# A change to a kernel

A Trainium2 kernel in Tile for eight cores. Each change is traced through the code before it is run; then its result is given, and at the end why.

## The inputs

From the reference program:

~~~python
D_MODEL = 1024
BATCH = 1
SEQ = 1024
DEPTH = 1
GRID_W = 64
CTX_LEN = 256
D_HYENA = D_MODEL // 2
SHORT_CONV = 3
FILTER_BANDS = 16
FILTER_EMB = 1 + 2 * FILTER_BANDS
FILTER_ORDER = 64
DECAY_TARGET = 1e-2
FAST_DECAY_PCT = 0.3
SLOW_DECAY_PCT = 1.5
HEAD_DIM = 64
D_ATTN = D_MODEL // 2
N_HEADS = D_ATTN // HEAD_DIM
N_KV_HEADS = N_HEADS // 4
GQA_GROUP = N_HEADS // N_KV_HEADS
D_KV = N_KV_HEADS * HEAD_DIM
WINDOW = 128
BLOCK = 128
NB_SIDE = WINDOW // BLOCK
KEYS_PER_BLOCK = (2 * NB_SIDE + 1) * BLOCK
ROPE_BASE = 10000.0
NEG_INF = -1e30
N_BRANCHES = 2
IN_SPLITS = (3 * D_HYENA, 3 * D_HYENA + D_ATTN, 3 * D_HYENA + D_ATTN + D_KV, 3 * D_HYENA + D_ATTN + 2 * D_KV)
IN_COLS = IN_SPLITS[-1] + N_BRANCHES * D_MODEL
N_GROUPS = 4
EXPERTS_PER_GROUP = 4
N_EXPERTS = N_GROUPS * EXPERTS_PER_GROUP
TOP_K = 2
D_EXPERT = D_MODEL // 4
LN_EPS = 1e-5
DEEPNORM_ALPHA = (2.0 * DEPTH) ** 0.25
DEEPNORM_BETA = (8.0 * DEPTH) ** -0.25
~~~

The reference program's inputs, by name, type and shape, before any split over the cores:

~~~text
x: bfloat16 [1, 1024, 1024]
c: bfloat16 [1, 1024]
ctx: bfloat16 [1, 256, 1024]
c_ctx: bfloat16 [1024]
ada_w: bfloat16 [1, 1024, 6144]
ada_b: bfloat16 [1, 6144]
w_in: bfloat16 [1, 1024, 4352]
hy_conv_w: bfloat16 [1, 3, 1, 1536]
hy_conv_b: bfloat16 [1, 1536]
hy_w1: bfloat16 [1, 33, 64]
hy_b1: bfloat16 [1, 64]
hy_w2: bfloat16 [1, 64, 64]
hy_b2: bfloat16 [1, 64]
hy_w3: bfloat16 [1, 64, 64]
hy_b3: bfloat16 [1, 64]
hy_w4: bfloat16 [1, 64, 1024]
hy_freq: bfloat16 [1, 64]
hy_bias: bfloat16 [1, 512]
attn_sinks: bfloat16 [1, 8]
w_branch_hy: bfloat16 [1, 512, 1024]
w_branch_attn: bfloat16 [1, 512, 1024]
w_out: bfloat16 [1, 1024, 1024]
ln1_g: bfloat16 [1, 1024]
ln1_b: bfloat16 [1, 1024]
w_group: bfloat16 [1, 1024, 4]
b_group: bfloat16 [1, 4]
w_router: bfloat16 [1, 1024, 16]
b_router: bfloat16 [1, 16]
w_gate_e: bfloat16 [1, 16, 1024, 256]
w_up_e: bfloat16 [1, 16, 1024, 256]
w_down_e: bfloat16 [1, 16, 256, 1024]
ln2_g: bfloat16 [1, 1024]
ln2_b: bfloat16 [1, 1024]
~~~

## The kernel

This version passes the check below. Parts that the changes do not touch are left out, as marked.

~~~python
import math
import ml_dtypes
import numpy as np
import concourse.bass as bass
from concourse import mybir
F32 = mybir.dt.float32
BF = mybir.dt.bfloat16
ACT = mybir.ActivationFunctionType
ALU = mybir.AluOpType
AX = mybir.AxisListType
GROUPS = [list(range(8))]
ALPHA = 2.0 ** 0.25
EPS = 1e-5
L = 1024
NEG = -1e30
def _tables():
    bf = ml_dtypes.bfloat16
    t = {}
    i = np.arange(L, dtype=np.float64)
    ang = np.pi * np.outer(2 * i + 1, 2 * i + 1) / 4096.0
    t["ctab"] = np.cos(ang).astype(bf)
    phi = np.pi * (i + 0.5) / 2048.0
# ... lines 23 to 38 left out
    col = np.tile(np.arange(64), 16)
    ra = np.concatenate([row[:, None] * inv, col[:, None] * inv], -1)
    ra = np.tile(np.repeat(ra.T, 2, axis=0), (2, 1))
# ... lines 42 to 52 left out
    t["cst"] = cst.astype(bf)
    cst2 = np.zeros((128, 4, 128), np.float32)
    cst2[:, 0] = np.arange(1, 129)[None]
    cst2[:, 1] = np.where(q <= k, 1.0, 0.0)
    al = np.float32(ALPHA).astype(bf).astype(np.float64)
    cst2[:, 2] = np.eye(128) * al
    cst2[:, 3] = np.eye(128) * (ALPHA - al)
    t["cst2"] = cst2.astype(bf)
    t["idf"] = np.eye(128, dtype=np.float32)
    return t
def input_shard_spec():
    a = ("core_a", "core_b", "hbm")
    return {
        "x": (None, a, None),
        "ctx": (None, a, None),
        "w_gate_e": (None, a, None, None),
        "w_up_e": (None, a, None, None),
        "w_down_e": (None, a, None, None),
    }
def kernel(tc, ins, outs):
# ... lines 73 to 75 left out
    V, S, G, PE, SY = nc.vector, nc.scalar, nc.gpsimd, nc.tensor, nc.sync
    def gather(out, in_, stream, pattern="R p f -> S p R f", **kw):
        with tc.collective(replica_groups=GROUPS, shared_outs=[out], sems=1, stream=stream) as cc:
            inc = cc.remote_dma_broadcast_einops(out, in_, remote_sem=cc.sems[0], **(kw or {"repeat": pattern}))
            cc.wait_inc(cc.sems[0], inc, acquire=[out])
    with tc.sbuf_pool(name="cpool", bufs=1) as cp, tc.sbuf_pool(name="work", bufs=2) as wp, \
            tc.psum_pool(name="ps", bufs=4) as pp, tc.tile_pool(name="dr", bufs=1, space=bass.MemoryType.DRAM) as dp:
        def sb(shape, dt=BF, name=None, tag=None):
            return cp.tile(shape, dt, name=name, tag=tag or name)
        def bank(dt=F32):
            return pp.tile([128, 512 if dt == F32 else 1024], dt, name="bank", tag="bank")
        adaw = ins["ada_w"][0].rearrange("(p k) n -> p k n", k=8)
        xs = sb([128, 1024], BF, "xs")
        S.dma_start(out=xs[:], in_=ins["x"][0])
        cs = sb([32, 1024], BF, "cs", "s2")
        S.dma_start(out=cs[:], in_=ins["ctx"][0])
# ... lines 92 to 99 left out
        S.dma_start(out=cst[:], in_=tab["cst"][:])
# ... lines 101 to 118 left out
        cols = [(wA[:, :, 0:64], pid * 64 + 1024), (wA[:, :, 64:128], pid * 64),
                (wB[:, :, 0:64], pid * 64 + 512), (wB[:, :, 64:128], kv + 2176),
                (wQ[:, :, 0:64], pid * 64 + 1536), (wQ[:, :, 64:128], kv + 2048)]
        for dst, off in cols[0:2]:
            SY.dma_start(out=dst, in_=win[:, :, bass.ds(off, 64)])
        def warm(n):
            pw = bank()
            for _ in range(n):
                PE.matmul(pw[:], ident, cst[:, 1:5, :].rearrange("p a b -> p (a b)"), start=True, stop=True)
        onesb = sb([128, 128], BF, "onesb")
        V.memset(onesb[:], 1.0)
        onef = sb([1, 128], F32, "onef")
        V.memset(onef[:], 1.0)
        mhalf = sb([128, 1], F32, "mhalf")
        V.memset(mhalf[:], -0.5)
        w1f = sb([97, 128], F32, "w1f")
        V.memset(w1f[:], 0.0)
        w2f = sb([128, 2, 128], F32, "w2f")
        V.memset(w2f[:], 0.0)
        upA = sb([128, 1026], BF, "upA", "s9")
        up1 = sb([64, 1026], BF, "up1", "s8")
        for t in (upA, up1):
            V.memset(t[:, 0:1], 0.0)
            V.memset(t[:, 1025:1026], 0.0)
        def stats(srcs, n=128):
            st = wp.tile([128, 2, 6], F32, name="bnst", tag="bnst")
            for j in range(2):
                V.bn_stats(out=st[0:n, j, :], in_=srcs[j])
            mv = wp.tile([128, 2], F32, name="bnmv", tag="bnmv")
            V.bn_aggr(out=mv[0:n], in_=st[0:n])
            rs = wp.tile([128, 1], F32, name="bnrs", tag="bnrs")
            V.tensor_scalar(out=rs[0:n], in0=mv[0:n, 1:2], scalar1=EPS, scalar2=None, op0=ALU.add)
            G.tensor_tensor(out=rs[0:n], in0=rs[0:n], in1=mhalf[0:n], op=ALU.pow)
            return mv, rs
        def halves(t, n=128):
            return [t[0:n, 0:512], t[0:n, 512:1024]]
        with tc.manual_schedule(engines={mybir.EngineType.PE, mybir.EngineType.DVE, mybir.EngineType.Activation, mybir.EngineType.SP}):
            mine = sb([128, 8, 160], BF, "mine")
            xh = sb([128, 1024], BF, "xh", "s0")
            ch = sb([32, 1024], BF, "ch", "s1")
            sc = sb([128, 8, 2], BF, "sc")
            evs = [sb([128, 8, 640], BF, f"ev{j}", f"big{j}") for j in range(2)]
            mv, rs = stats(halves(xs))
            mvc, rsc = stats(halves(cs, 32), 32)
            V.tensor_scalar(out=xh[:], in0=xs[:], scalar1=mv[:, 0:1], scalar2=rs[:], op0=ALU.subtract, op1=ALU.mult)
            V.tensor_scalar(out=ch[:], in0=cs[:], scalar1=mvc[0:32, 0:1], scalar2=rsc[0:32], op0=ALU.subtract, op1=ALU.mult)
            S.activation(sc[:], cin[:], ACT.Silu)
            pt = bank(BF)
# ... lines 167 to 171 left out
            V.tensor_copy(mine[:, 0:4, 0:128], pt[:, 0:512].rearrange("p (k t) -> p k t", k=4))
            S.copy(mine[:, 4:8, 0:128], pt[:, 512:1024].rearrange("p (k t) -> p k t", k=4))
            V.tensor_copy(mine[:, :, 128:160], pc[:, 0:256].rearrange("p (k t) -> p k t", k=8))
            for j in range(2):
                gather(evs[j][:], mine[:, 4 * j:4 * j + 4, :].rearrange("p k t -> p (k t)"), "x" if j == 0 else "y")
            cwr = sb([4, 3, 64], BF, "cwr")
            V.memset(cwr[0:1, 0, 0:1], 0.0)
            SY.dma_start(out=cwr[0:3], in_=ins["hy_conv_w"][0, :, 0, :].rearrange("t (j c) -> t j c", j=3)[:, :, bass.ds(pid * 64, 64)])
            SY.dma_start(out=cwr[3:4], in_=ins["hy_conv_b"][:].rearrange("o (j c) -> o j c", j=3)[:, :, bass.ds(pid * 64, 64)])
            for dst, off in cols[2:6]:
                SY.dma_start(out=dst, in_=win[:, :, bass.ds(off, 64)])
            decay = sb([128, 8, 64], F32, "decay", "s4")
            SY.dma_start(out=decay[:], in_=tab["decay"][:, bass.ds(pid * 64, 64)].rearrange("(k p) c -> p k c", p=128))
# ... lines 185 to 188 left out
            for h in range(2):
                SY.dma_start(out=ctab[h][:], in_=tab["ctab"][:].rearrange("(k p) n -> p k n", p=128)[:, :, 512 * h:512 * h + 512])
            rope = sb([128, 2, 1024], BF, "rope", "x1")
            SY.dma_start(out=rope[:], in_=tab["rope"][:])
            tw = sb([128, 8, 2], F32, "tw")
# ... lines 194 to 200 left out
            SY.dma_start(out=adaB[:], in_=adaw[:, :, bass.ds(pid * 512 + 2048, 512)])
            cst2 = sb([128, 4, 128], BF, "cst2")
            SY.dma_start(out=cst2[:], in_=tab["cst2"][:])
            idf = sb([128, 128], F32, "idf")
            SY.dma_start(out=idf[:], in_=tab["idf"][:])
# ... lines 206 to 210 left out
            SY.dma_start(out=brb[:, 4:20], in_=ins["b_router"][:])
            wed = sb([128, 2, 2, 1024], BF, "wed")
            for e in range(2):
                SY.dma_start(out=wed[:, e], in_=ins["w_down_e"][0, e].rearrange("(k p) n -> p k n", p=128))
            pa = bank()
            for j in range(2):
                for k in range(8):
                    PE.matmul(pa[:, 2 * j:2 * j + 2], adaA[:, k, 128 * j:128 * j + 128], sc[:, k, :], start=(k == 0), stop=False)
                PE.matmul(pa[:, 2 * j:2 * j + 2], adab[:, 128 * j:128 * j + 128], onesb[0:1, 0:2], start=False, stop=True)
            mA = sb([128, 4], F32, "mA")
            V.tensor_copy(mA[:], pa[:, 0:4])
# ... lines 222 to 230 left out
            frq = sb([128, 1], F32, "frq")
            V.tensor_scalar(out=frq[:], in0=fb[:, 0:1], scalar1=1.0 / (2 * math.pi), scalar2=None, op0=ALU.mult)
            fbb = sb([128, 3], F32, "fbb")
            V.tensor_scalar(out=fbb[:], in0=fb[:, 1:4], scalar1=frq[:], scalar2=None, op0=ALU.mult)
            def layer(l, src):
                ps = bank()
                PE.matmul(ps[:], w1f[:] if l == 0 else w2f[:, l - 1, :], src[:], start=True, stop=True)
                a = wp.tile([128, 512], F32, name="fa", tag="w2a")
                V.tensor_scalar(out=a[:], in0=ps[:], scalar1=frq[:], scalar2=fbb[:, l:l + 1], op0=ALU.mult, op1=ALU.add)
                rr = wp.tile([128, 512], F32, name="fr", tag="w2b")
                V.tensor_scalar(out=rr[:], in0=a[:], scalar1=12582912.0, scalar2=12582912.0, op0=ALU.add, op1=ALU.subtract)
                V.tensor_tensor(out=a[:], in0=a[:], in1=rr[:], op=ALU.subtract)
                hdn = wp.tile([128, 512], F32 if l < 2 else BF, name="hdn", tag="hdn")
                S.activation(hdn[:], a[:], ACT.Sin, scale=2 * math.pi)
                return hdn
# ... lines 246 to 254 left out
            def modulated(k):
                o, i_, s1, s2 = hT[:, k, :].rearrange("p (r t) -> p r t", r=8), evk[k][:, :, 0:128], mod[:, 8 + k, 0:1], mod[:, k, 0:1]
                if k % 4 == 3:
                    S.activation(o, i_, ACT.Identity, bias=s2, scale=s1)
                else:
                    V.tensor_scalar(out=o, in0=i_, scalar1=s1, scalar2=s2, op0=ALU.mult, op1=ALU.add)
# ... lines 261 to 268 left out
            def proj(w):
                ps = [bank(), bank()]
                for k in range(8):
                    for n in range(2):
                        PE.matmul(ps[n][:], w[:, k, :], hT[:, k, 512 * n:512 * n + 512], start=(k == 0), stop=(k == 7))
                return ps
            def conv(dst, up, c, n):
                t = wp.tile([128, 1024], BF, name="cv", tag="w2b")
                V.tensor_scalar(out=t[0:n], in0=up[0:n, 1:1025], scalar1=c[0:n, 1:2], scalar2=c[0:n, 3:4], op0=ALU.mult, op1=ALU.add)
                V.scalar_tensor_tensor(out=t[0:n], in0=up[0:n, 0:1024], scalar=c[0:n, 0:1], in1=t[0:n], op0=ALU.mult, op1=ALU.add)
                V.scalar_tensor_tensor(out=dst, in0=up[0:n, 2:1026], scalar=c[0:n, 2:3], in1=t[0:n], op0=ALU.mult, op1=ALU.add)
# ... lines 280 to 348 left out
            def rope_(n):
                s_ = slice(512 * n, 512 * n + 512)
                psw = bank()
                PE.matmul(psw[:], cst[:, 1, :], qk[:, s_], start=True, stop=True)
                ta = wp.tile([128, 512], BF, name="ta", tag="xa", bufs=1)
                tb = wp.tile([128, 512], BF, name="tb", tag="xb", bufs=1)
                V.tensor_tensor(out=ta[:], in0=qk[:, s_], in1=rope[:, 0, s_], op=ALU.mult)
                V.tensor_tensor(out=tb[:], in0=psw[:], in1=rope[:, 1, s_], op=ALU.mult)
                V.tensor_tensor(out=rot[:, s_], in0=ta[:], in1=tb[:], op=ALU.add)
                V.tensor_copy(kk[:, s_], rot[64:128, s_])
            tho = sb([128, 8, 256], BF, "tho", "m8a")
            open_ = {}
            def gates(t, u):
                if u == 0:
                    open_[t] = bank()
                pg = open_[t]
                for k in range(8):
                    PE.matmul(pg[:, 256 * u:256 * u + 256], hT[:, k, 128 * (t + u):128 * (t + u) + 128],
                              wG[:, k].rearrange("p j c -> p (j c)"), start=(k == 0), stop=(k == 7))
                if u == 1:
                    S.activation(tho[:, t:t + 2, :], pg[:].rearrange("p (u c) -> p u c", u=2), ACT.Tanh, scale=0.5)
# ... lines 370 to 401 left out
            modd = dp.tile([1, 4096], F32, name="modd")
# ... lines 403 to 411 left out
            def dft(h):
                fp = pp.tile([128, 4, 4, 64], F32, name="fp", tag="sp", bufs=2)
                for kc in range(4):
                    for t in range(8):
                        PE.matmul(fp[:, kc].rearrange("p a c -> p (a c)"), ctab[h][:, t, 128 * kc:128 * kc + 128],
                                  R4[:, t].rearrange("p a c -> p (a c)"), start=(t == 0), stop=(t == 7))
                return fp
            def spectrum(h, fp):
# ... lines 420 to 423 left out
                Hr = wp.tile(sh3, BF, name="Hr", tag="Hr")
                Hi = wp.tile(sh3, BF, name="Hi", tag="Hi")
                t1, t2, t3, t4 = (wp.tile(sh3, F32, name=f"t{i}", tag=f"t{i}", bufs=1) for i in range(4))
# ... lines 427 to 435 left out
                m = [wp.tile(sh3, BF, name=f"m{i}", tag=f"m{i}") for i in range(4)]
# ... lines 437 to 442 left out
            def inverse():
                py = [bank(), bank()]
                for kc in range(8):
                    for j, yy in enumerate((Yr, Yz)):
                        for n in range(2):
                            mv_ = ctab[n][:, kc, :] if j == 0 else ctab[1 - n][:, kc, ::-1]
                            PE.matmul(py[n][64 * n:64 * n + 64, :], yy[:, kc, :], mv_, start=(j == 0 and kc == 0), stop=(j == 1 and kc == 7))
                V.tensor_tensor(out=Yc[64:128, 0:4, :], in0=py[0][0:64, :].rearrange("p (a b) -> p a b", b=128),
                                in1=x0l[:].rearrange("p (a b) -> p a b", b=128), op=ALU.mult)
                V.tensor_tensor(out=Yc[64:128, 4:8, :], in0=py[1][64:128, :].rearrange("p (a b) -> p a b", b=128),
                                in1=vx0[64:128, 512:1024].rearrange("p (a b) -> p a b", b=128), op=ALU.mult)
            st = {}
            def blocks(n):
                return [n] + ([n - 1] if n > 0 else []) + ([n + 1] if n < 7 else [])
            def smm(n):
                q = rot[0:64, 128 * n:128 * n + 128]
                sp = pp.tile([128, 1024], F32, name="sp", tag="sp", bufs=2)
                PE.matmul(sp[:, 0:256], q, kc_[:], start=True, stop=True)
                for i, bl in enumerate(blocks(n)):
                    o = 256 + 128 * i
                    PE.matmul(sp[:, o:o + 128], q, kk[:, 128 * bl:128 * bl + 128], start=True, stop=(bl == n))
                    if bl != n:
                        PE.matmul(sp[:, o:o + 128], ident, cst[:, 2 if bl < n else 3, :], start=False, stop=True)
                st["s", n] = sp
            def smx(n):
                sp = st.pop(("s", n))
                nk = 256 + 128 * len(blocks(n))
                mx = wp.tile([128, 1], F32, name="mx", tag="mx")
                V.reduce_max(out=mx[:], in_=sp[:, 0:nk], axis=AX.X)
                nm = wp.tile([128, 1], F32, name="nm", tag="nm")
                V.tensor_scalar(out=nm[:], in0=mx[:], scalar1=-0.125, scalar2=nsink[:], op0=ALU.mult, op1=ALU.min)
                P = wp.tile([128, 640], BF, name="P", tag="P")
                sm = wp.tile([128, 2], F32, name="sm", tag="sm")
                S.activation(P[:, 0:nk], sp[:, 0:nk], ACT.Exp, bias=nm[:], scale=0.125, accum_out=sm[:, 0:1])
                S.activation(sm[:, 1:2], nm[:], ACT.Exp, bias=psink[:])
                st[n] = (P, sm, nk)
            def flip(n):
                P, sm, nk = st[n]
                den = wp.tile([128, 1], F32, name="den", tag="den")
                V.tensor_tensor(out=den[:], in0=sm[:, 0:1], in1=sm[:, 1:2], op=ALU.add)
                V.reciprocal(out=den[:], in_=den[:])
                Pn = wp.tile([128, 640], BF, name="Pn", tag="Pn")
                V.tensor_scalar(out=Pn[:, 0:nk], in0=P[:, 0:nk], scalar1=den[:], scalar2=None, op0=ALU.mult)
                ptp = bank(BF)
                for i in range(nk // 128):
                    PE.transpose(ptp[:, 128 * i:128 * i + 128], Pn[:, 128 * i:128 * i + 128], ident)
                PT = wp.tile([128, 640], BF, name="PT", tag="PT")
                S.copy(PT[:, 0:nk], ptp[:, 0:nk])
                st[n] = PT
            def values(n):
                PT = st.pop(n)
                if n % 4 == 0:
                    st["po"] = bank()
                po = st["po"]
                vals = [vc[:, 0, :], vc[:, 1, :]] + [va[:, bl, :] for bl in blocks(n)]
                for i, vv in enumerate(vals):
                    PE.matmul(po[0:64, 128 * (n % 4):128 * (n % 4) + 128], vv, PT[:, 128 * i:128 * i + 128], start=(i == 0), stop=(i == len(vals) - 1))
                if n % 4 == 3:
                    S.copy(Yc[0:64, n - 3:n + 1, :], po[0:64, :].rearrange("p (a b) -> p a b", b=128))
            f0 = dft(0)
            spectrum(0, f0)
# ... lines 504 to 514 left out
            wbo = sb([128, 2, 8, 1024], BF, "wbo_", "wbo")
            wb, wo = wbo[:, 0], wbo[:, 1]
            SY.dma_start(out=wb[64:128], in_=ins["w_branch_hy"][0].rearrange("(r c) n -> c r n", c=64))
            SY.dma_start(out=wb[0:64], in_=ins["w_branch_attn"][0].rearrange("(r c) n -> c r n", c=64))
            SY.dma_start(out=wo, in_=ins["w_out"][0].rearrange("(k p) n -> p k n", p=128))
            g1b, g2b = (sb([128, 1024], F32, f"bc{h}", f"tc{h}") for h in range(2))
            for t, o in ((g1b, 0), (g2b, 3072)):
# ... lines 522 to 524 left out
            SY.dma_start(out=g8[8:16], in_=ins["ln1_b"][0].rearrange("(k p) -> k p", p=128))
            s8_ = sb([16, 128], F32, "s8_")
            SY.dma_start(out=s8_[:], in_=modd[0, 1024:3072].rearrange("(k p) -> k p", p=128))
            mg = sb([128, 1024], BF, "mg", "s11")
            mgT = sb([128, 8, 128], BF, "mgT", "s12")
            r4 = lambda ap: ap.rearrange("p (a b) -> p a b", b=128)
            we = sb([128, 2, 2, 8, 256], BF, "we", "ht")
            weg, weu = we[:, 0], we[:, 1]
            for e in range(2):
                SY.dma_start(out=weg[:, e], in_=ins["w_gate_e"][0, e].rearrange("(k p) f -> p k f", p=128))
                SY.dma_start(out=weu[:, e], in_=ins["w_up_e"][0, e].rearrange("(k p) f -> p k f", p=128))
            lnp = sb([128, 4, 1024], BF, "lnp", "m8a")
            for j, n in enumerate(["ln1_g", "ln1_b", "ln2_g", "ln2_b"]):
                SY.dma_start(out=lnp[:, j, :], in_=ins[n][:].to_broadcast([128, 1024]))
            g1h = sb([128, 1024], BF, "g1h", "s9")
            g2h = sb([128, 1024], BF, "g2h", "s8")
            fill = {0: (4, 1), 1: (6, 0), 2: (6, 1)}
            for n in range(8):
                if n < 6:
                    smm(n + 2)
                flip(n)
                if n < 6:
                    smx(n + 2)
                if n == 3:
                    S.activation(g1h[:], g1b[:], ACT.Copy, scale=0.5)
                if n == 7:
                    S.copy(g2h[:], g2b[:])
                if n > 3:
                    V.tensor_tensor(out=wo[:, n - 4, :], in0=wo[:, n - 4, :], in1=g1h[:], op=ALU.mult)
                if n in fill:
                    gates(*fill[n])
# ... lines 556 to 559 left out
        gather(th[:].rearrange("p r j c -> p r (j c)"), tho[:], "y", rearrange="R p S f -> S p R f")
        Ya = sb([128, 8, 128], BF, "Ya", "s13")
        gather(Ya[:], Yc[:], "x", rearrange="R p S f -> S p R f")
        with tc.manual_schedule(engines={mybir.EngineType.PE, mybir.EngineType.DVE, mybir.EngineType.Activation}):
            lh = sb([128, 8, 3], F32, "lh")
# ... lines 565 to 569 left out
            PE.transpose(psc[:, 0:16], s8_[:], idf[0:16, 0:16])
            sT = sb([128, 16], F32, "sT")
            V.tensor_copy(sT[:, 0:8], psc[:, 0:8])
            V.tensor_scalar(out=sT[:, 8:16], in0=psc[:, 8:16], scalar1=1.0, scalar2=None, op0=ALU.add)
            wm = sb([128, 8, 20], F32, "wm")
            V.tensor_tensor(out=wm[:], in0=wr[:], in1=sT[:, 8:16].unsqueeze(2).to_broadcast([128, 8, 20]), op=ALU.mult)
            wg = sb([128, 8, 20], F32, "wg")
            V.tensor_tensor(out=wg[:], in0=wm[:], in1=lh[:, :, 0:1].to_broadcast([128, 8, 20]), op=ALU.mult)
            prw = bank()
            for k in range(8):
                PE.matmul(prw[0:3, 0:20], lh[:, k, :], wm[:, k, :], start=(k == 0), stop=(k == 7))
            prs = bank()
            for k in range(8):
                PE.matmul(prs[0:1, 0:20], sT[:, k:k + 1], wr[:, k, :], start=(k == 0), stop=(k == 7))
            rows = sb([3, 20], F32, "rows")
            V.tensor_copy(rows[:], prw[0:3, 0:20])
            V.tensor_tensor(out=br[:], in0=br[:], in1=prs[0:1, 0:20], op=ALU.add)
            pco = bank()
            for j in range(3):
                PE.matmul(pco[:, 32 * j:32 * j + 20], idf[0:3, j:j + 1].to_broadcast([3, 128]), rows[:], start=True, stop=True)
            PE.matmul(pco[:, 96:116], onef[:], br[:], start=True, stop=True)
            rcc = sb([128, 4, 20], F32, "rcc")
            V.tensor_copy(rcc[:], pco[:, 0:128].rearrange("p (a b) -> p a b", b=32)[:, :, 0:20])
            shb = sb([128, 8], BF, "shb")
            V.tensor_copy(shb[:], sT[:, 0:8])
            pbe = bank()
            for j in range(2):
                for e in range(2):
                    for f in range(2):
                        q = 4 * j + 2 * e + f
                        for k in range(8):
                            PE.matmul(pbe[:, q:q + 1], we[:, j, e, k, 128 * f:128 * f + 128], shb[:, k:k + 1], start=(k == 0), stop=(k == 7))
            ebias = sb([128, 2, 2, 2], F32, "ebias")
            V.tensor_copy(ebias[:], pbe[:, 0:8].rearrange("p (j e f) -> p j e f", j=2, e=2))
            for k in range(4, 8):
                V.tensor_tensor(out=wo[:, k, :], in0=wo[:, k, :], in1=g1h[:], op=ALU.mult)
            for k in range(8):
                if k < 5:
                    S.activation(we[:, :, :, k, :], we[:, :, :, k, :], ACT.Copy, scale=sT[:, 8 + k:9 + k])
                else:
                    V.tensor_scalar(out=we[:, :, :, k, :], in0=we[:, :, :, k, :], scalar1=sT[:, 8 + k:9 + k], scalar2=None, op0=ALU.mult)
            warm(3)
            br_ = []
            for n in range(2):
                s_ = slice(512 * n, 512 * n + 512)
                ph_, pa_ = bank(), bank()
                for r in range(8):
                    PE.matmul(ph_[:], Ya[64:128, r, :], wb[64:128, r, s_], start=(r == 0), stop=(r == 7))
                    PE.matmul(pa_[:], Ya[0:64, r, :], wb[0:64, r, s_], start=(r == 0), stop=(r == 7))
                br_.append((ph_, pa_))
            for n in range(2):
                s_ = slice(512 * n, 512 * n + 512)
                ph_, pa_ = br_[n]
                ma = wp.tile([128, 512], BF, name="ma", tag="xa", bufs=1)
                mb = wp.tile([128, 512], BF, name="mb", tag="xb", bufs=1)
                V.scalar_tensor_tensor(out=r4(ma[:]), in0=th[:, 4 * n:4 * n + 4, 0, :], scalar=1.0, in1=r4(ph_[:]), op0=ALU.add, op1=ALU.mult)
                V.scalar_tensor_tensor(out=r4(mb[:]), in0=th[:, 4 * n:4 * n + 4, 1, :], scalar=1.0, in1=r4(pa_[:]), op0=ALU.add, op1=ALU.mult)
                V.tensor_tensor(out=mg[:, s_], in0=ma[:], in1=mb[:], op=ALU.add)
            for n in range(2):
                for f in range(2):
                    V.tensor_tensor(out=wed[:, n, f, :], in0=wed[:, n, f, :], in1=g2h[:], op=ALU.mult)
            x1 = sb([128, 1024], F32, "x1", "x1")
            pxo = pp.tile([128, 2, 512], F32, name="pxo", tag="sp", bufs=2)
            for m in range(2):
                for j in range(2):
                    PE.matmul(pxo[:, m, :], cst2[:, 2 + j, :], xs[:, 512 * m:512 * m + 512], start=(j == 0), stop=False)
            for n in range(2):
                pmg = bank(BF)
                for k in range(4):
                    PE.transpose(pmg[:, 128 * k:128 * k + 128], mg[:, 512 * n + 128 * k:512 * n + 128 * k + 128], ident)
                S.copy(mgT[:, 4 * n:4 * n + 4, :], pmg[:, 0:512].rearrange("p (a b) -> p a b", b=128))
                if n == 0:
                    for k in range(4):
                        for m in range(2):
                            PE.matmul(pxo[:, m, :], mgT[:, k, :], wo[:, k, 512 * m:512 * m + 512], start=False, stop=False)
            for m in range(2):
                for k in range(4, 8):
                    PE.matmul(pxo[:, m, :], mgT[:, k, :], wo[:, k, 512 * m:512 * m + 512], start=False, stop=(k == 7))
        xp = sb([128, 1024], F32, "xp", "wG")
        x1T = sb([128, 8, 128], F32, "x1T", "q4")
        for n in range(2):
            S.copy(xp[:, 512 * n:512 * n + 512], pxo[:, n, :])
            pt2 = bank()
            for k in range(4):
                kk_ = 4 * n + k
                PE.transpose(pt2[:, 128 * k:128 * k + 128], xp[:, 128 * kk_:128 * kk_ + 128], idf[:])
            S.copy(x1T[:, 4 * n:4 * n + 4, :], pt2[:].rearrange("p (a b) -> p a b", b=128))
        pr = bank()
        for k in range(8):
            PE.matmul(pr[:, 0:20], x1T[:, k, :], wg[:, k, :], start=(k == 0), stop=(k == 7))
        done = []
        def norm_affine(dst, src_, mul, add):
            mv, rs = stats([src_[:, 0:512], src_[:, 512:1024]])
            done.extend([mv, rs])
            for n in range(2):
                s_ = slice(512 * n, 512 * n + 512)
                V.scalar_tensor_tensor(out=dst[:, s_], in0=src_[:, s_], scalar=mv[:, 0:1], in1=mul[:, s_], op0=ALU.subtract, op1=ALU.mult)
            for n in range(2):
                s_ = slice(512 * n, 512 * n + 512)
                V.scalar_tensor_tensor(out=dst[:, s_], in0=dst[:, s_], scalar=rs[:], in1=add[:, s_], op0=ALU.mult, op1=ALU.add)
        norm_affine(x1, pxo[:].rearrange("p a b -> p (a b)"), lnp[:, 0, :], lnp[:, 1, :])
        mv0, rs0 = done
        lt0 = sb([128, 20], F32, "lt0")
        V.scalar_tensor_tensor(out=lt0[:], in0=rcc[:, 0, :], scalar=mv0[:, 0:1], in1=pr[:, 0:20], op0=ALU.mult, op1=ALU.subtract)
        lt1 = sb([128, 20], F32, "lt1")
        V.scalar_tensor_tensor(out=lt1[:], in0=lt0[:], scalar=rs0[:], in1=rcc[:, 1, :], op0=ALU.mult, op1=ALU.subtract)
        mv, rs = stats(halves(x1))
        lt = sb([128, 20], F32, "lt")
        V.scalar_tensor_tensor(out=lt[:], in0=rcc[:, 2, :], scalar=mv[:, 0:1], in1=lt1[:], op0=ALU.mult, op1=ALU.add)
        nrs = sb([128, 1], F32, "nrs")
        V.tensor_scalar(out=nrs[:], in0=rs[:], scalar1=-1.0, scalar2=None, op0=ALU.mult)
        nmr = sb([128, 1], F32, "nmr")
        V.tensor_tensor(out=nmr[:], in0=mv[:, 0:1], in1=nrs[:], op=ALU.mult)
        h2b = sb([128, 1024], BF, "h2b", "s8")
        for n in range(2):
            S.activation(h2b[:, 512 * n:512 * n + 512], x1[:, 512 * n:512 * n + 512], ACT.Identity, bias=nmr[:], scale=rs[:])
        lg = sb([128, 20], F32, "lg")
        V.scalar_tensor_tensor(out=lg[:], in0=lt[:], scalar=nrs[:], in1=rcc[:, 3, :], op0=ALU.mult, op1=ALU.add)
        gm = sb([128, 1], F32, "gm")
        V.reduce_max(out=gm[:], in_=lg[:, 0:4], axis=AX.X)
        ohb = sb([128, 4], BF, "ohb")
        V.tensor_scalar(out=ohb[:], in0=lg[:, 0:4], scalar1=gm[:], scalar2=None, op0=ALU.is_ge)
        pps = bank()
        PE.matmul(pps[:, 0:4], cst2[:, 1, :], ohb[:], start=True, stop=True)
        PE.matmul(pps[0:1, 8:12], onesb[:, 0:1], ohb[:], start=True, stop=True)
        pmk = sb([128, 4], BF, "pmk")
        V.tensor_tensor(out=pmk[:], in0=pps[:, 0:4], in1=ohb[:], op=ALU.mult)
        perm = []
        for rd in range(2):
            pe_ = sb([128, 4, 64], BF, f"perm{rd}")
            V.tensor_tensor(out=pe_[:], in0=cst2[:, 0, 64 * rd:64 * rd + 64].unsqueeze(1).to_broadcast([128, 4, 64]),
                            in1=pmk[:].unsqueeze(2).to_broadcast([128, 4, 64]), op=ALU.is_equal)
            perm.append(pe_)
        mo = sb([128, 7, 2048], BF, "mo", "wbo")
        rcv = [sb([128, 2, 8, 256], BF, f"rcv{rd}", f"big{rd}") for rd in range(2)]
        def spread(rd, h):
            sp = pp.tile([128, 4, 4, 64], F32, name="spm", tag="sp", bufs=2)
            for k in range(4):
                PE.matmul(sp[:, k].rearrange("p g w -> p (g w)"), h2b[:, 128 * (4 * h + k):128 * (4 * h + k) + 128],
                          perm[rd][:].rearrange("p g w -> p (g w)"), start=True, stop=True)
            snd = mo[:, 2 * rd + h, :].rearrange("p (g d k w) -> p g d k w", g=4, d=2, k=4)
            S.copy(snd[:, :, 0], sp[:].rearrange("p k g w -> p g k w"))
        def double(rd, h):
            snd = mo[:, 2 * rd + h, :].rearrange("p (g d f) -> p g d f", g=4, d=2)
            V.tensor_copy(snd[:, :, 1], snd[:, :, 0])
            gather(rcv[rd][:, h], mo[:, 2 * rd + h, :].rearrange("p (s f) -> p s f", s=8), "xy"[h], rearrange="R p S f -> S p R f")
        gsnd = [mo[:, 4, 1024 * rd:1024 * rd + 1024].rearrange("p (s f) -> p s f", s=8) for rd in range(2)]
        grc = [sb([128, 8, 128], BF, f"grc{rd}", ("s13", "s12")[rd]) for rd in range(2)]
        def send_gates(rd):
            pg_ = sb([128, 4, 4, 64], BF, f"pgt{rd}", f"s{4 + rd}")
            V.tensor_tensor(out=pg_[:], in0=perm[rd][:].unsqueeze(2).to_broadcast([128, 4, 4, 64]),
                                                in1=gat[:].rearrange("p (g e) -> p g e", e=4).unsqueeze(3).to_broadcast([128, 4, 4, 64]), op=ALU.mult)
            for b in range(2):
                pgb = bank()
                PE.matmul(pgb[:], onesb[:], pg_[:, 2 * b:2 * b + 2].rearrange("p g e w -> p (g e w)"), start=True, stop=True)
                S.copy(gsnd[rd][:, 4 * b:4 * b + 4, :], pgb[:].rearrange("p (s f) -> p s f", s=4))
            gather(grc[rd][:], gsnd[rd], "a", rearrange="R p S f -> S p R f")
        with tc.manual_schedule(engines={mybir.EngineType.DVE, mybir.EngineType.PE}):
            oh = sb([128, 4], F32, "oh")
            V.tensor_scalar(out=oh[:], in0=ohb[:], scalar1=-NEG, scalar2=-NEG, op0=ALU.mult, op1=ALU.subtract)
            ml = sb([128, 16], F32, "ml")
            V.tensor_tensor(out=ml[:].rearrange("p (g e) -> p g e", e=4), in0=lg[:, 4:20].rearrange("p (g e) -> p g e", e=4),
# ... lines 732 to 734 left out
            ng = sb([128, 2], F32, "ng")
            V.tensor_scalar(out=ng[:, 0:1], in0=gm[:], scalar1=-1.0, scalar2=None, op0=ALU.mult)
            V.tensor_scalar(out=ng[:, 1:2], in0=m8[:, 0:1], scalar1=-1.0, scalar2=None, op0=ALU.mult)
            eg = sb([128, 4], F32, "eg")
            dn = sb([128, 2], F32, "dn")
            S.activation(eg[:], lg[:, 0:4], ACT.Exp, bias=ng[:, 0:1], accum_out=dn[:, 0:1])
            ee = sb([128, 16], F32, "ee")
            S.activation(ee[:], ml[:], ACT.Exp, bias=ng[:, 1:2])
            spread(0, 0)
            spread(0, 1)
            double(0, 0)
            sel = sb([128, 16], F32, "sel")
            V.scalar_tensor_tensor(out=sel[:], in0=ml[:], scalar=m8[:, 1:2], in1=ee[:], op0=ALU.is_ge, op1=ALU.mult)
            V.reduce_sum(out=dn[:, 1:2], in_=sel[:], axis=AX.X)
            dd = sb([128, 1], F32, "dd")
            V.tensor_tensor(out=dd[:], in0=dn[:, 0:1], in1=dn[:, 1:2], op=ALU.mult)
            V.reciprocal(out=dd[:], in_=dd[:])
            gat = sb([128, 16], BF, "gat")
            V.tensor_scalar(out=gat[:], in0=sel[:], scalar1=dd[:], scalar2=None, op0=ALU.mult)
            double(0, 1)
            send_gates(0)
            PT = {}
            def transposed(rd):
                ptp = bank(BF)
                for g in range(4):
                    for n in range(2):
                        PE.transpose(ptp[64 * n:64 * n + 64, 128 * g:128 * g + 128], perm[rd][:, g, :], ident)
                pt_ = sb([128, 4, 128], BF, f"PTr{rd}")
                S.copy(pt_[:], ptp[:, 0:512].rearrange("p (g t) -> p g t", g=4))
                PT[rd] = pt_
            transposed(0)
            warm(8)
        cnt = sb([1, 4], F32, "cnt")
        V.tensor_copy(cnt[:], pps[0:1, 8:12])
        call = sb([1, 8, 4], F32, "call")
        gather(call[:], cnt[:], "a")
        cmx = sb([1, 1], F32, "cmx")
        V.reduce_max(out=cmx[:], in_=call[:].rearrange("p a b -> p (a b)"), axis=AX.X)
        cmi = sb([1, 1], mybir.dt.int32, "cmi")
        V.tensor_copy(cmi[:], cmx[:])
        hid = [[[sb([128, 512], BF, f"hid{rd}{e}{f}", f"s{[[0, 1, 2, 3], [6, 7, 9, 10]][rd][2 * e + f]}") for f in range(2)] for e in range(2)] for rd in range(2)]
        def up(rd):
            for e in range(2):
# ... lines 778 to 784 left out
                for f in range(2):
                    sg = wp.tile([128, 512], BF, name="sg", tag="sg")
                    S.activation(sg[:], ps[f][0][:], ACT.Silu, bias=ebias[:, 0, e, f:f + 1])
                    sgg = wp.tile([128, 512], BF, name="sgg", tag="P")
                    V.tensor_tensor(out=sgg[:].rearrange("p (r w) -> p r w", w=64), in0=sg[:].rearrange("p (r w) -> p r w", w=64),
                                    in1=grc[rd][:, :, 64 * e:64 * e + 64], op=ALU.mult)
                    V.scalar_tensor_tensor(out=hid[rd][e][f][:], in0=ps[f][1][:], scalar=ebias[:, 1, e, f:f + 1], in1=sgg[:], op0=ALU.add, op1=ALU.mult)
        def down(rd, ysnd, c):
            for r2 in range(4):
                pd = bank()
                for u in range(2):
                    R = 2 * r2 + u
                    for i in range(4):
                        for n in range(2):
                            PE.matmul(pd[64 * n:64 * n + 64, 256 * u:256 * u + 256], hid[rd][i // 2][i % 2][:, 64 * R:64 * R + 64],
                                      wed[:, i // 2, i % 2, 512 * n + 256 * c:512 * n + 256 * c + 256], start=(i == 0), stop=(i == 3))
                (S.copy if r2 % 2 == 0 else V.tensor_copy)(ysnd[:, 2 * r2:2 * r2 + 2, :], pd[:].rearrange("p (u f) -> p u f", u=2))
        up(0)
        ys0 = sb([128, 2, 8, 256], BF, "ys0", "tc1")
        yrc0 = sb([128, 2, 8, 256], BF, "yrc0", "big0")
        x2 = sb([128, 2, 2, 256], F32, "x2", "wG")
        st2 = sb([128, 2, 6], F32, "st2")
        cv = lambda ap, c: ap.rearrange("p (n c f) -> p n c f", n=2, c=2)[:, :, c, :]
        def combine(rd, yrc, c):
            py = pp.tile([128, 2, 512], F32, name="pyo", tag="sp", bufs=2)
            for R in range(8):
                for n in range(2):
                    PE.matmul(py[:, n, 0:256], PT[rd][64 * n:64 * n + 64, R // 2, :], yrc[64 * n:64 * n + 64, c, R, :],
                              start=(R == 0), stop=(R == 7))
            return py
# ... lines 815 to 817 left out
        full = nc.values_load(cmi[0:1, 0:1], min_val=0, max_val=128)
        with tc.If(full > 64):
            for h in range(2):
                spread(1, h)
# ... lines 822 to 828 left out
                down(1, ys1, c)
                gather(yrc1[:, c], ys1, "xy"[c], rearrange="R p S f -> S p R f")
            for c in range(2):
                py = combine(1, yrc1, c)
                V.scalar_tensor_tensor(out=cv(x1[:], c), in0=py[:, :, 0:256], scalar=1.0 / ALPHA, in1=cv(x1[:], c), op0=ALU.mult, op1=ALU.add)
        for c in range(2):
            py = combine(0, yrc0, c)
            V.scalar_tensor_tensor(out=x2[:, c], in0=cv(x1[:], c), scalar=ALPHA, in1=py[:, :, 0:256], op0=ALU.mult, op1=ALU.add)
            V.bn_stats(out=st2[:, c, :], in_=x2[:, c].rearrange("p n f -> p (n f)"))
        mv2 = sb([128, 2], F32, "mv2")
        V.bn_aggr(out=mv2[:], in_=st2[:])
        rs2 = sb([128, 1], F32, "rs2")
        V.tensor_scalar(out=rs2[:], in0=mv2[:, 1:2], scalar1=EPS, scalar2=None, op0=ALU.add)
        G.tensor_tensor(out=rs2[:], in0=rs2[:], in1=mhalf[:], op=ALU.pow)
        nm2 = sb([128, 1], F32, "nm2")
        V.tensor_scalar(out=nm2[:], in0=mv2[:, 0:1], scalar1=rs2[:], scalar2=-1.0, op0=ALU.mult, op1=ALU.mult)
        ob = sb([128, 2, 2, 256], BF, "ob", "s8")
        xn2 = sb([128, 2, 2, 256], BF, "xn2", "s9")
        for c in range(2):
            S.activation(xn2[:, c], x2[:, c], ACT.Identity, bias=nm2[:], scale=rs2[:])
            V.tensor_tensor(out=xn2[:, c], in0=xn2[:, c], in1=cv(lnp[:, 2, :], c), op=ALU.mult)
            V.tensor_tensor(out=ob[:, c], in0=xn2[:, c], in1=cv(lnp[:, 3, :], c), op=ALU.add)
        for c in range(2):
            oa = sb([128, 8, 512], BF, f"oa{c}", f"big{c}")
            gather(oa[:], ob[:, c].rearrange("p n f -> p (n f)"), "xy"[c])
            for n in range(2):
                (SY if n == 0 else S).dma_start(out=outs[0][0].rearrange("(r p) f -> p r f", p=128)[:, :, 512 * n + 256 * c:512 * n + 256 * c + 256],
                                                in_=oa[:, :, 256 * n:256 * n + 256])
~~~

## The check

Each version is built for the chip and then run in the instruction-level simulator with its race detector on. The run must end, and the outputs must be finite and agree with the reference within bounds. A version can fail by a data race, a semaphore race, a deadlock, NaN or inf, wrong values, a read of memory that it has not written, or a refusal by the build. The simulator fills memory that was never written with NaN and refuses most reads of bytes that still belong to an earlier tile. Tile gives a tile its slot at its first write; tiles of one tag take their slots in the order in which the code first writes them, while other ready work may be reordered; a deadlock over slots is found when the kernel is built. The race detector takes semaphore waits and drains, with what follows from them, as order. Queue order serves between TensorE's matmuls and transposes, except in the row-tile case below; on another engine it does not order a compute instruction's write after an earlier compute instruction's read, whatever the distance. It also counts as data races, when nothing orders them, two engines on one PSUM bank and 32-partition quadrant, reads included; two matmuls from different row tiles of one tiling mode into one bank and quadrant; and two Pool instructions in which different Q7 cores both read or both write the same 16 partitions, the cores being counted from each operand's start partition. A wait on an engine's compute instruction covers its earlier compute instructions. Most reads of SBUF or PSUM bytes last written under another tensor's name are refused, padding included.

## Change 1, to the kernel above

~~~diff
--- before.py
+++ after.py
@@ -140,10 +140,11 @@
         for t in (upA, up1):
             V.memset(t[:, 0:1], 0.0)
             V.memset(t[:, 1025:1026], 0.0)
-        def stats(srcs, n=128):
-            st = wp.tile([128, 2, 6], F32, name="bnst", tag="bnst")
-            for j in range(2):
-                V.bn_stats(out=st[0:n, j, :], in_=srcs[j])
+        def stats(srcs, n=128, st=None):
+            if st is None:
+                st = wp.tile([128, 2, 6], F32, name="bnst", tag="bnst")
+                for j in range(2):
+                    V.bn_stats(out=st[0:n, j, :], in_=srcs[j])
             mv = wp.tile([128, 2], F32, name="bnmv", tag="bnmv")
             V.bn_aggr(out=mv[0:n], in_=st[0:n])
             rs = wp.tile([128, 1], F32, name="bnrs", tag="bnrs")
@@ -537,7 +538,7 @@
             for j, n in enumerate(["ln1_g", "ln1_b", "ln2_g", "ln2_b"]):
                 SY.dma_start(out=lnp[:, j, :], in_=ins[n][:].to_broadcast([128, 1024]))
             g1h = sb([128, 1024], BF, "g1h", "s9")
-            g2h = sb([128, 1024], BF, "g2h", "s8")
+            g2h = sb([128, 1024], BF, "g2h", "tc0")
             fill = {0: (4, 1), 1: (6, 0), 2: (6, 1)}
             for n in range(8):
                 if n < 6:
@@ -590,6 +591,17 @@
             PE.matmul(pco[:, 96:116], onef[:], br[:], start=True, stop=True)
             rcc = sb([128, 4, 20], F32, "rcc")
             V.tensor_copy(rcc[:], pco[:, 0:128].rearrange("p (a b) -> p a b", b=32)[:, :, 0:20])
+            for k in range(4, 8):
+                V.tensor_tensor(out=wo[:, k, :], in0=wo[:, k, :], in1=g1h[:], op=ALU.mult)
+            warm(6)
+            br_ = []
+            for n in range(2):
+                s_ = slice(512 * n, 512 * n + 512)
+                ph_, pa_ = bank(), bank()
+                for r in range(8):
+                    PE.matmul(ph_[:], Ya[64:128, r, :], wb[64:128, r, s_], start=(r == 0), stop=(r == 7))
+                    PE.matmul(pa_[:], Ya[0:64, r, :], wb[0:64, r, s_], start=(r == 0), stop=(r == 7))
+                br_.append((ph_, pa_))
             shb = sb([128, 8], BF, "shb")
             V.tensor_copy(shb[:], sT[:, 0:8])
             pbe = bank()
@@ -599,24 +611,6 @@
                         q = 4 * j + 2 * e + f
                         for k in range(8):
                             PE.matmul(pbe[:, q:q + 1], we[:, j, e, k, 128 * f:128 * f + 128], shb[:, k:k + 1], start=(k == 0), stop=(k == 7))
-            ebias = sb([128, 2, 2, 2], F32, "ebias")
-            V.tensor_copy(ebias[:], pbe[:, 0:8].rearrange("p (j e f) -> p j e f", j=2, e=2))
-            for k in range(4, 8):
-                V.tensor_tensor(out=wo[:, k, :], in0=wo[:, k, :], in1=g1h[:], op=ALU.mult)
-            for k in range(8):
-                if k < 5:
-                    S.activation(we[:, :, :, k, :], we[:, :, :, k, :], ACT.Copy, scale=sT[:, 8 + k:9 + k])
-                else:
-                    V.tensor_scalar(out=we[:, :, :, k, :], in0=we[:, :, :, k, :], scalar1=sT[:, 8 + k:9 + k], scalar2=None, op0=ALU.mult)
-            warm(3)
-            br_ = []
-            for n in range(2):
-                s_ = slice(512 * n, 512 * n + 512)
-                ph_, pa_ = bank(), bank()
-                for r in range(8):
-                    PE.matmul(ph_[:], Ya[64:128, r, :], wb[64:128, r, s_], start=(r == 0), stop=(r == 7))
-                    PE.matmul(pa_[:], Ya[0:64, r, :], wb[0:64, r, s_], start=(r == 0), stop=(r == 7))
-                br_.append((ph_, pa_))
             for n in range(2):
                 s_ = slice(512 * n, 512 * n + 512)
                 ph_, pa_ = br_[n]
@@ -625,14 +619,15 @@
                 V.scalar_tensor_tensor(out=r4(ma[:]), in0=th[:, 4 * n:4 * n + 4, 0, :], scalar=1.0, in1=r4(ph_[:]), op0=ALU.add, op1=ALU.mult)
                 V.scalar_tensor_tensor(out=r4(mb[:]), in0=th[:, 4 * n:4 * n + 4, 1, :], scalar=1.0, in1=r4(pa_[:]), op0=ALU.add, op1=ALU.mult)
                 V.tensor_tensor(out=mg[:, s_], in0=ma[:], in1=mb[:], op=ALU.add)
-            for n in range(2):
-                for f in range(2):
-                    V.tensor_tensor(out=wed[:, n, f, :], in0=wed[:, n, f, :], in1=g2h[:], op=ALU.mult)
+            ebias = sb([128, 2, 2, 2], F32, "ebias")
+            V.tensor_copy(ebias[:], pbe[:, 0:8].rearrange("p (j e f) -> p j e f", j=2, e=2))
+            for k in range(8):
+                V.tensor_scalar(out=we[:, :, :, k, :], in0=we[:, :, :, k, :], scalar1=sT[:, 8 + k:9 + k], scalar2=None, op0=ALU.mult)
             x1 = sb([128, 1024], F32, "x1", "x1")
-            pxo = pp.tile([128, 2, 512], F32, name="pxo", tag="sp", bufs=2)
+            pxo = [pp.tile([128, 1024], F32, name=f"pxo{m}", tag="sp", bufs=2)[:, 0:512] for m in range(2)]
             for m in range(2):
                 for j in range(2):
-                    PE.matmul(pxo[:, m, :], cst2[:, 2 + j, :], xs[:, 512 * m:512 * m + 512], start=(j == 0), stop=False)
+                    PE.matmul(pxo[m], cst2[:, 2 + j, :], xs[:, 512 * m:512 * m + 512], start=(j == 0), stop=False)
             for n in range(2):
                 pmg = bank(BF)
                 for k in range(4):
@@ -641,14 +636,16 @@
                 if n == 0:
                     for k in range(4):
                         for m in range(2):
-                            PE.matmul(pxo[:, m, :], mgT[:, k, :], wo[:, k, 512 * m:512 * m + 512], start=False, stop=False)
+                            PE.matmul(pxo[m], mgT[:, k, :], wo[:, k, 512 * m:512 * m + 512], start=False, stop=False)
             for m in range(2):
                 for k in range(4, 8):
-                    PE.matmul(pxo[:, m, :], mgT[:, k, :], wo[:, k, 512 * m:512 * m + 512], start=False, stop=(k == 7))
+                    PE.matmul(pxo[m], mgT[:, k, :], wo[:, k, 512 * m:512 * m + 512], start=False, stop=(k == 7))
         xp = sb([128, 1024], F32, "xp", "wG")
         x1T = sb([128, 8, 128], F32, "x1T", "q4")
+        st1 = sb([128, 2, 6], F32, "st1")
         for n in range(2):
-            S.copy(xp[:, 512 * n:512 * n + 512], pxo[:, n, :])
+            V.bn_stats(out=st1[:, n, :], in_=pxo[n])
+            S.copy(xp[:, 512 * n:512 * n + 512], pxo[n])
             pt2 = bank()
             for k in range(4):
                 kk_ = 4 * n + k
@@ -657,18 +654,13 @@
         pr = bank()
         for k in range(8):
             PE.matmul(pr[:, 0:20], x1T[:, k, :], wg[:, k, :], start=(k == 0), stop=(k == 7))
-        done = []
-        def norm_affine(dst, src_, mul, add):
-            mv, rs = stats([src_[:, 0:512], src_[:, 512:1024]])
-            done.extend([mv, rs])
-            for n in range(2):
-                s_ = slice(512 * n, 512 * n + 512)
-                V.scalar_tensor_tensor(out=dst[:, s_], in0=src_[:, s_], scalar=mv[:, 0:1], in1=mul[:, s_], op0=ALU.subtract, op1=ALU.mult)
-            for n in range(2):
-                s_ = slice(512 * n, 512 * n + 512)
-                V.scalar_tensor_tensor(out=dst[:, s_], in0=dst[:, s_], scalar=rs[:], in1=add[:, s_], op0=ALU.mult, op1=ALU.add)
-        norm_affine(x1, pxo[:].rearrange("p a b -> p (a b)"), lnp[:, 0, :], lnp[:, 1, :])
-        mv0, rs0 = done
+        mv0, rs0 = stats(None, st=st1)
+        for n in range(2):
+            s_ = slice(512 * n, 512 * n + 512)
+            V.scalar_tensor_tensor(out=x1[:, s_], in0=pxo[n], scalar=mv0[:, 0:1], in1=lnp[:, 0, s_], op0=ALU.subtract, op1=ALU.mult)
+        for n in range(2):
+            s_ = slice(512 * n, 512 * n + 512)
+            V.scalar_tensor_tensor(out=x1[:, s_], in0=x1[:, s_], scalar=rs0[:], in1=lnp[:, 1, s_], op0=ALU.mult, op1=ALU.add)
         lt0 = sb([128, 20], F32, "lt0")
         V.scalar_tensor_tensor(out=lt0[:], in0=rcc[:, 0, :], scalar=mv0[:, 0:1], in1=pr[:, 0:20], op0=ALU.mult, op1=ALU.subtract)
         lt1 = sb([128, 20], F32, "lt1")
@@ -753,6 +745,9 @@
             V.tensor_scalar(out=gat[:], in0=sel[:], scalar1=dd[:], scalar2=None, op0=ALU.mult)
             double(0, 1)
             send_gates(0)
+            for n in range(2):
+                for f in range(2):
+                    V.tensor_tensor(out=wed[:, n, f, :], in0=wed[:, n, f, :], in1=g2h[:], op=ALU.mult)
             PT = {}
             def transposed(rd):
                 ptp = bank(BF)
@@ -841,13 +836,15 @@
         V.tensor_scalar(out=rs2[:], in0=mv2[:, 1:2], scalar1=EPS, scalar2=None, op0=ALU.add)
         G.tensor_tensor(out=rs2[:], in0=rs2[:], in1=mhalf[:], op=ALU.pow)
         nm2 = sb([128, 1], F32, "nm2")
-        V.tensor_scalar(out=nm2[:], in0=mv2[:, 0:1], scalar1=rs2[:], scalar2=-1.0, op0=ALU.mult, op1=ALU.mult)
         ob = sb([128, 2, 2, 256], BF, "ob", "s8")
-        xn2 = sb([128, 2, 2, 256], BF, "xn2", "s9")
-        for c in range(2):
-            S.activation(xn2[:, c], x2[:, c], ACT.Identity, bias=nm2[:], scale=rs2[:])
-            V.tensor_tensor(out=xn2[:, c], in0=xn2[:, c], in1=cv(lnp[:, 2, :], c), op=ALU.mult)
-            V.tensor_tensor(out=ob[:, c], in0=xn2[:, c], in1=cv(lnp[:, 3, :], c), op=ALU.add)
+        xn2 = sb([128, 2, 256], BF, "xn2", "s9")
+        with tc.manual_schedule(engines={mybir.EngineType.DVE}):
+            V.scalar_tensor_tensor(out=x2[:, 0], in0=x2[:, 0], scalar=mv2[:, 0:1], in1=cv(lnp[:, 2, :], 0), op0=ALU.subtract, op1=ALU.mult)
+            V.tensor_scalar(out=nm2[:], in0=mv2[:, 0:1], scalar1=rs2[:], scalar2=-1.0, op0=ALU.mult, op1=ALU.mult)
+            S.activation(xn2[:], x2[:, 1], ACT.Identity, bias=nm2[:], scale=rs2[:])
+            V.scalar_tensor_tensor(out=ob[:, 0], in0=x2[:, 0], scalar=rs2[:], in1=cv(lnp[:, 3, :], 0), op0=ALU.mult, op1=ALU.add)
+            V.tensor_tensor(out=xn2[:], in0=xn2[:], in1=cv(lnp[:, 2, :], 1), op=ALU.mult)
+            V.tensor_tensor(out=ob[:, 1], in0=xn2[:], in1=cv(lnp[:, 3, :], 1), op=ALU.add)
         for c in range(2):
             oa = sb([128, 8, 512], BF, f"oa{c}", f"big{c}")
             gather(oa[:], ob[:, c].rearrange("p n f -> p (n f)"), "xy"[c])
~~~

### Trace

1. The diff, in order.
 - `stats` takes an optional `st` and then skips the `bnst` tile.
 - `g2h` moves from tag `s8` to `tc0`.
 - In the first block after the gathers, the `wo` multiplies for k 4..7, `warm(6)` and the branch matmuls move up ahead of `shb`/`pbe`. `ebias` and the `we` scaling move below the `ma`/`mb`/`mg` loop, and all eight scalings are on DVE.
 - The `wed` multiplies move after `send_gates(0)`.
 - `pxo` becomes two `sp` tiles, each sliced to 512 columns.
 - `st1` (48 bytes per partition) is new, filled per half by `bn_stats`; `norm_affine` is unrolled.
 - The final norm is rewritten: an in-place `x2[:, 0]`, a half-size `xn2` and a DVE manual schedule.

2. `stats`. The two early calls, `stats(halves(xs))` and `stats(halves(cs, 32), 32)`, leave `st=None` and make their own tile. `stats(None, st=st1)` never indexes `srcs`, and `bn_aggr` reads `st1[0:128]`, both rows of which are written by `V.bn_stats(out=st1[:, n, :], in_=pxo[n])` for n = 0, 1. The parameter hides the outer dictionary `st`, as the local did. The `bnmv`/`bnrs` tags have two slots: `mv0, rs0` take one, and `mv, rs` from `stats(halves(x1))` the other while `lt1` still reads `rs0`. The count is unchanged.

3. `g2h` in `tc0`. Does it overwrite `g1b`, or wait on it in a cycle? `g1b` is `bc0` in `tc0`, 4 KiB; `g2h` needs 2 KiB. The printed read of `g1b` is `S.activation(g1h[:], g1b[:], ...)` at n = 3, and `S.copy(g2h[:], g2b[:])` at n = 7 comes later in ACT's program order, so the release precedes the first write. `g2h` now lives until the `wed` multiplies in the later manual block. Under the old tag `s8`, `h2b` would have needed that slot first; now `s8` goes `up1`, `h2b`, `ob`, and no printed tile asks for `tc0` after `g2h`. `ys0` takes `tc1`, whose `g2b` is last read at n = 7. Lines 556 to 559 and 822 to 828 are unseen and not judged.

4. Bank slots in the reordered block (four, one bank each): `psc` 0, `prw` 1, `prs` 2, `pco` 3. Then `pw` of `warm(6)` takes 0 after the `sT` copies, `ph_`(0) takes 1 after `rows`, `pa_`(0) takes 2 after the `br` add, `ph_`(1) takes 3 after the `rcc` copy, and `pa_`(1) takes 0 after `pw`. All those releasing DVE reads stand before the `wo` multiplies, so nothing DVE must do first depends on the branch matmuls.
 Counted from `psc`, `pbe` is now the tenth tile while four are live. Is that a cycle? PE waits at `pbe` for slot 1, freed by `ma` for n = 0. DVE's order is `rcc`, the `wo` multiplies, `shb`, then `ma`. `ma` needs `ph_`(0), earlier on PE, and `th`, from a gather of `tho` issued before the block. `ebias`, which needs `pbe`, sits after both `mg` halves. DVE therefore reaches `ma` without `pbe`, and the chain runs out.
 Next, `pmg` for n = 0 needs slot 2, freed by `mb` for n = 0, and `pmg` for n = 1 needs slot 3, freed by `ma` for n = 1; both precede `ebias` on DVE. No loop exists.

5. Row tiles. `ph_` uses rows 64..127 and `pa_` rows 0..63 in separate banks. Bank 0 goes from `pw` (128 rows) to `pa_`(1) (64 rows): the full array against a row tile is not two row tiles of one mode, which is the case the check counts. `pco` uses K = 3 and K = 1, and its bank passes to `ph_`(1) only through the DVE `rcc` read, whose semaphore orders them. `pbe` enters bank 1 after the DVE read of `ph_`(0), ordered likewise.

6. `pbe` accumulation. Eight columns, eight matmuls each, one group closed before the next opens. The Trainium skill's PSUM page says a first matmul clears the bank's bits but not its data, so finished columns survive. `we` is read here unscaled, and the scaling writes come later in program order with `ebias` between; Tile adds the write-after-read. `shb` and `sT` are written before. On values, `ACT.Copy` with a scale and a DVE multiply both compute `we * sT`; the [P,1] fp32 scalar is legal beside bf16 data.

7. `wo` ahead of the branches. `wb` and `wo` are halves of one tile with disjoint bytes; `g1h` is written at n = 3 of the earlier loop. Indices 4..7 complete 0..3, each multiplied once, before the `pxo` matmuls.

8. `pxo`. Two `[128, 1024]` F32 tiles of 4 KiB match the `sp` size with `bufs=2`, so PSUM stays at 4 + 4 banks. First writes go m = 0, then m = 1; the earlier score tiles were read by the `smx` calls. Both slots stay live until the two `x1` multiplies, and `spread` comes after them, so its wait has an end. Each half keeps `start` on the first identity matmul and `stop` at k = 7, alone in its own bank. Columns 512..1023 are unwritten; does anything read them? Every use is `pxo[m]` or `pxo[n]`, sliced `[:, 0:512]`, so no.
 `V.bn_stats(... in_=pxo[n])` and `S.copy(xp..., pxo[n])` read one bank from two engines, which the PSUM page calls a collision when simultaneous. They are accesses to one tile, and Tile serializes a same-bank pair of two engines within a tensor, reads included. The `x1` multiplies read the same bank and are ordered the same way. Each has a single PSUM input, with `lnp` in SBUF.

9. Unrolled norm. (pxo − mean)·g for both halves, then ·rs0 + b. `lt0` and `lt1` take `mv0, rs0` as before, and no printed line uses `done` any more.

10. `wed` multiplies. `wed` was loaded early; printed readers are the `down` matmuls, after `up(0)`. Four multiplies touch each (n, f) once. In the DVE/PE order they sit between `send_gates(0)` and `transposed(0)` and wait only on `g2h` and `wed`, both long written.

11. Final norm. `x2[:, 0] = (x2 - mean)*g` in place: could it overtake `bn_stats` reading the same bytes on DVE? Queue order would not serve, but `bn_stats` writes `st2`, `bn_aggr` reads it and the in-place write needs `mv2`, so waits chain them. Input and output addresses coincide element by element. `nm2` waits for `rs2` from Pool, which needs only `mv2`. ACT writes all of `xn2` ([128, 2, 256]) from `x2[:, 1]`, then DVE multiplies it; `ob[:, 0]` and `ob[:, 1]` are both filled before the gathers. ACT's input `nm2` precedes DVE's wait on `xn2`, so no cycle. Algebra: (x−m)·g·rs + b equals the former result for c = 0, and c = 1 is unchanged. `xn2` is smaller than its `s9` slot.

12. Weighing. No open fault remains. The riskiest new access is `pbe` needing a bank slot while four branch tiles live; `ma` for n = 0, placed on DVE before `ebias`, closes it. Next is the two-engine read of `pxo[n]`, closed by Tile's same-bank serialization. The forecast is a pass, with residual risk in the unseen lines.

Verdict before the run: it passes the check (chance of passing: 90 in 100).

### Result

The version passed the check.

## Why change 1 passed

A near version deadlocked:

~~~text
concourse.bass_interp.DeadlockException: Deadlock detected!
Tile h2b_1388 (needed by I-1389, InstActivation from kernel.py::677) is waiting for a slot of tag 's8' of pool 'cpool' (bufs=1); all of that tag's slots are held by g2h_842.
If the tiles on a line above must be live at the same time, raise bufs= for their tag or give some of them another tag.
Core 0, ins I-1428, InstMatmult from kernel.py::700 deadlocked waiting for instruction I-1389, InstActivation from kernel.py::677 to complete in instruction I-1428
Core 0, ins I-1429, InstMatmult from kernel.py::700 deadlocked waiting for instruction I-1389, InstActivation from kernel.py::677 to complete in instruction I-1429
[cut]
~~~

From that version to this one:

~~~diff
--- before.py
+++ after.py
@@ -539,5 +539,5 @@
                 SY.dma_start(out=lnp[:, j, :], in_=ins[n][:].to_broadcast([128, 1024]))
             g1h = sb([128, 1024], BF, "g1h", "s9")
-            g2h = sb([128, 1024], BF, "g2h", "s8")
+            g2h = sb([128, 1024], BF, "g2h", "tc0")
             fill = {0: (4, 1), 1: (6, 0), 2: (6, 1)}
             for n in range(8):
~~~

The place most easily broken is the lifetime of `g2h`. Change 1 moves its last readers, the `wed` multiplies, from before `pxo` to after `send_gates(0)`. Those stand behind `double(0, 0)` and `double(0, 1)` on DVE, which copy what `spread` made from `h2b`. `h2b` has tag `s8`, and `cpool` has `bufs=1`.

With `g2h` still in `s8`, as in the near version, `h2b`'s first write, `S.activation(h2b[:, ...], ...)`, needs a slot that only the `wed` multiplies release. In the manual DVE order these come after work that needs `h2b`. The message says so: `h2b_1388` waits for `s8`, all held by `g2h_842`, and `InstMatmult` I-1428 and I-1429 wait for I-1389, the `h2b` activation. Counted from the diff's hunk headers, line 700 is the matmul in `spread`.

The line that keeps it right is `g2h = sb([128, 1024], BF, "g2h", "tc0")`. The tag's earlier tile is `g1b`, whose printed read at n = 3 precedes `g2h`'s first write at n = 7, both on ACT in program order; no later printed tile takes `tc0`. The rule, one slot held until the last reader, comes from the code's `bufs=1` and the message.

On a chip. No chip run of this version is shown, and a pass in the simulator leaves that open.

The trace in hindsight. The forecast was right. Step 3 decided it: it noted that `g2h` now lives to the later `wed` multiplies and that under `s8` "`h2b` would have needed that slot first". It did not carry this through DVE's order to the cycle, and the last step ranked `pbe` riskiest instead; the near run points at `s8`.

Step 4's "`pbe` is now the tenth tile while four are live" holds when counted from `psc`: after `psc`, `prw`, `prs`, `pco`, `pw` and four branch banks, it is the tenth from there, and `pw` is done, so the four live are the branch tiles.

The pass settles the doubts over the `pbe` slots, the `pxo` halves and the in-place `x2`, in the checker. Step 3 left unseen lines unjudged.

To carry over. When a change moves a tile's last reader later in a manually ordered engine, list the next tile of its tag in a one-slot pool, and check that no work ahead of that reader depends on that next tile.
